# A change to a kernel

A Trainium2 kernel in Tile. Each change is traced through the code before it is run; then its result is given, and at the end why.

## The inputs

From the reference program:

~~~python
D_MODEL = 1024
BATCH = 1
SEQ = 256
DEPTH = 4
N_MIXERS = 3
RET_HEADS = 4
RET_DK = D_MODEL // RET_HEADS
RET_DV = 2 * RET_DK
RET_CHUNK = 128
GN_EPS = 1e-5
LRU_WIDTH = (5 * D_MODEL) // 4
LRU_BLOCKS = 10
LRU_BLOCK_DIM = LRU_WIDTH // LRU_BLOCKS
CONV_WIDTH = 4
LRU_C = 8.0
MLA_HEADS = 8
MLA_NOPE = 128
MLA_ROPE = 64
MLA_V = 128
MLA_Q_RANK = 384
MLA_KV_RANK = 256
ATTN_BLOCK = 128
D_FF = 4 * D_MODEL
ROPE_BASE = 10000.0
LN_EPS = 1e-5
RMS_EPS = 1e-6
ALPHA = (2.0 * DEPTH) ** 0.25
BETA = (8.0 * DEPTH) ** -0.25
N_RET = (DEPTH + 2) // 3
N_LRU = (DEPTH + 1) // 3
N_MLA = DEPTH // 3
DEPTH_2 = 1
GRID_W = 64
DILATED_GROUPS = ((128, 1), (512, 4), (2048, 16))
N_GROUPS_A = len(DILATED_GROUPS)
HEADS_PER_GROUP_A = 8
HEAD_DIM_A = 64
N_HEADS_A = N_GROUPS_A * HEADS_PER_GROUP_A
GROUP_WIDTH_A = HEADS_PER_GROUP_A * HEAD_DIM_A
A_QKV_WIDTH = 3 * N_HEADS_A * HEAD_DIM_A
BAND_BLK = 64
N_HEADS_B = 8
N_KV_B = 2
GQA_GROUP_B = N_HEADS_B // N_KV_B
HEAD_DIM_B = 128
def setup_inputs(seed=0):
    out = dict(first_inputs(seed))
    for name, value in second_inputs(seed + 1).items():
        if name != "x":
            out[name + "_2"] = value
    return out
def setup_inputs(seed=0):
    import zlib
    import numpy as np
    out = dict(_drawn_inputs(seed))
    spreads = {}
    factors = {'ret_gn_g': 8.0,
     'lru_conv_b': 8.0,
     'lru_b_a': 8.0,
     'lru_b_x': 8.0,
     'mla_q_norm': 8.0,
     'mla_kv_norm': 8.0,
     'mla_w_uq': 3.061,
     'mix_norm_2': 6.994,
     'b_gate_2': 8.0,
     'q_norm_2': 8.0,
     'k_norm_2': 8.0,
     'ffn2_norm_2': 2.87}
    for name, (base, spread) in spreads.items():
        noise = np.random.default_rng([zlib.crc32(name.encode()), seed]).standard_normal(out[name].shape)
        drawn = base * np.exp(spread * noise) if base else spread * noise
        out[name] = __import__('jax').numpy.asarray(drawn.astype(out[name].dtype))
    for name, factor in factors.items():
        out[name] = (out[name] * factor).astype(out[name].dtype)
    return out
~~~

## The kernel

This version passes the check below. Parts that the changes do not touch are left out, as marked.

~~~python
from contextlib import ExitStack
import numpy as np
import concourse.bass as bass
import concourse.tile as tile
from concourse import mybir
from concourse._compat import with_exitstack
F32 = mybir.dt.float32
F32R = mybir.dt.float32r
I32 = mybir.dt.int32
AF = mybir.ActivationFunctionType
ALU = mybir.AluOpType
AX = mybir.AxisListType
PSUM = bass.MemoryType.PSUM
DRAM = bass.MemoryType.DRAM
P = 128
S = 256
D = 1024
KD = D // P
# ... lines 19 to 27 left out
SPLIT_AHEAD = 5
# ... lines 29 to 85 left out
        for step, j in LRU_STEPS:
# ... lines 87 to 186 left out
def _consts():
# ... lines 188 to 213 left out
    for k, v in c.items():
        part = 2 if k.startswith("ax") else 1 if k in ("dec", "cmask") else 0
        off[k] = (part, sum(a.shape[1] for a in arrs[part]), v.shape[1])
        arrs[part].append(v.astype(np.float32))
    arr = [np.ascontiguousarray(np.concatenate(a, 1)) for a in arrs]
    hot = []
    for dil, odd in ((1, 0), (1, 1), (4, 0), (16, 0)):
# ... lines 221 to 224 left out
        hot.append(np.concatenate([oh.astype(np.float32),
# ... lines 226 to 230 left out
def kernel_body(ctx, tc, d, out, dbg=None):
    nc = tc.nc
    ctx.enter_context(tc.manual_schedule())
    nv, ns, ng, nt = nc.vector, nc.scalar, nc.gpsimd, nc.tensor
    const = ctx.enter_context(tc.tile_pool(name="const", bufs=1))
    rawp = ctx.enter_context(tc.tile_pool(name="rawp", bufs=RAW_BUFS))
# ... lines 237 to 240 left out
    sm = ctx.enter_context(tc.tile_pool(name="sm", bufs=4))
    accp = ctx.enter_context(tc.tile_pool(name="accp", bufs=1, space=PSUM))
    pp = ctx.enter_context(tc.tile_pool(name="pp", bufs=4, space=PSUM))
    drp = ctx.enter_context(tc.tile_pool(name="drp", bufs=1, space=DRAM))
    def stt(o, a, s, b, op0, op1):
        nv.scalar_tensor_tensor(out=o, in0=a, scalar=s, in1=b, op0=op0, op1=op1)
    def tt(o, a, b, op, eng=None):
        (eng or nv).tensor_tensor(out=o, in0=a, in1=b, op=op)
    def ts2(o, a, s1, s2, op0, op1):
        nv.tensor_scalar(out=o, in0=a, scalar1=s1, scalar2=s2, op0=op0, op1=op1)
    def ts1(o, a, s1, op0):
        nv.tensor_scalar(out=o, in0=a, scalar1=s1, scalar2=None, op0=op0)
    def act(o, i, f, **kw):
        ns.activation(out=o, in_=i, func=f, **kw)
    def mm(o, a, b, start, stop):
        nt.matmul(out=o, lhsT=a, rhs=b, start=start, stop=stop)
    MUL, ADD, SUB, MAX = ALU.mult, ALU.add, ALU.subtract, ALU.max
    def psb(name="pp"):
        return pp.tile([P, 512], F32, tag="pp", name=name)
    def split(src, h, l):
        ns.copy(out=h, in_=src)
        tt(l, src, h.bitcast(F32), SUB)
    seg_off = {}
    offs = []
    for e in STREAM:
# ... lines 266 to 272 stand in the diff
        n_split = min(n_split, st["base"] + HL_BUFS)
        while True:
            k = st["dma"]
            held = [st["split"]] + st["whole"] + [n for n, _ in st["late"] or ()]
            if k < n_dma and k - min(held) < RAW_BUFS:
                c = _width(STREAM[k])
                t = rawp.tile([P, CMAX], F32, tag="raw", name="raw")
# ... lines 280 to 294 left out
            if k in WHOLE:
                st["hl"][k] = t[:, :c]
                st["whole"].append(k)
# ... lines 298 to 300 left out
            ns.copy(out=hl[:, 0, :c], in_=t[:, :c])
            low = (hl[:, 1, :c], t[:, :c], hl[:, 0, :c].bitcast(F32), SUB)
            if st["late"] is None or k < st["soon"]:
                tt(*low)
            else:
# ... lines 306 to 311 stand in the diff
        if st["late"]:
            st["late"] = st["late"][n:]
    def low_parts(late, soon=0):
        st["soon"] = st["i"] + soon
        old, st["late"] = st["late"] or [], [] if late else None
        for k, low in old:
            if late and k >= st["soon"]:
                st["late"].append((k, low))
            else:
                tt(*low)
# ... lines 322 to 324 left out
            st["base"] = st["i"]
    def get(name):
        i = st["i"]
        e = STREAM[i]
        assert e[1] == name, (i, e, name)
# ... lines 330 to 335 stand in the diff
            return hl
        c, kk = _width(e), e[4]
        return [hl[:, n, :c].rearrange("p (k w) -> p k w", k=kk) for n in range(2)]
    def ws(ps, ch, xT, kk, c0=0, first=True, last=True):
        h, l = ch
        for k in range(kk):
            w = slice(c0, c0 + P)
            mm(ps, h[:, k, w], xT[:, k, 0, :], first and k == 0, False)
            mm(ps, h[:, k, w], xT[:, k, 1, :], False, False)
            mm(ps, l[:, k, w], xT[:, k, 0, :], False, last and k == kk - 1)
    def ws2(bank, ch, xT, kk, c0=0):
        h, l = ch
        w = slice(c0, c0 + P)
        for k in range(kk):
            mm(bank, h[:, k, w], xT[:, k], k == 0, False)
            mm(bank[:, :S], l[:, k, w], xT[:, k, 0, :], False, k == kk - 1)
    def ws2_sum(bank, o):
        nv.tensor_reduce(out=o, in_=bank.rearrange("p (a n) -> p n a", a=2), axis=AX.X, op=ADD)
    def xs(ps, ch, xT, t, k0, kk, first, last, w0=0, w=None):
# ... lines 355 to 361 left out
    def xs_front(items, xT, after=None):
        pin(True)
        low_parts(True)
        chs = [get(item[0]) for item in items]
        def part(t, c, passes):
            tok = slice(t * P, (t + 1) * P)
            _, k0, kk, outs, last = items[c]
# ... lines 369 to 373 left out
        for t in range(2):
            for c in range(len(chs)):
                part(t, c, ((0, 0), (1, 0)))
                if t == 0 and c >= len(chs) - 2:
                    yield
# ... lines 379 to 403 left out
    def down_tail(acc, get_item, n_items, perm=False):
# ... lines 405 to 407 left out
        for t in range(2):
            tok = slice(t, S, 2) if perm else slice(t * P, (t + 1) * P)
            for n in range(2):
                w = slice(n * 512, (n + 1) * 512)
                for j, (hid, (h, l)) in enumerate(items):
                    if t == 1 and n == 1 and j >= n_items - 2:
# ... lines 414 to 416 left out
                        yield acc[t]
# ... lines 418 to 421 left out
            yield acc[t]
        pin(False)
    def front(names, xT, banks, done, stops=(2, 4)):
        pin(True)
        low_parts(True)
        out = [(get(name), banks()) for name in names]
        for g in range(2):
            for n, (ch, ps) in enumerate(out):
                for k in range(4 * g, 4 * g + 4):
                    mm(ps[:, 0:S], ch[0][:, k], xT[:, k, :, 0:P], k == 0, False)
                if g == 1 and n in stops:
                    yield
        low_next(2)
        for ch, ps in out:
            for k in range(4):
                mm(ps[:, S:2 * S], ch[0][:, k], xT[:, k, :, P:S], False, False)
        for n, (ch, ps) in enumerate(out):
# ... lines 439 to 441 left out
            for k in range(KD):
                mm(v[:, :, 0], ch[1][:, k], xT[:, k, 0, :].rearrange("p (t n) -> p t n", t=2),
                   False, k == KD - 1)
            if n == len(out) - 3:
# ... lines 446 to 460 stand in the diff
            n[0] += 1
            if n[0] > 2:
                return psb("fr")
            tag = f"a0{n[0] - 1}"
# ... lines 465 to 486 left out
    nv.memset(mhalf, -0.5)
    def rsqrt(o, v, mul, add):
        n = v.shape[-1]
        e = sm.tile([P, 16], F32, tag="ve", name="ve")
        ts2(e[:, :n], v, mul, add, MUL, ADD)
        tt(o, e[:, :n], mhalf[:, :n], ALU.pow, ng)
    def to_xT(xT, y, t, halves=(0, 1)):
        for g in halves:
            if t == 0:
                ps = psb("trp")
# ... lines 497 to 503 left out
    def new_xT():
        return xtp.tile([P, KD, 2, S], F32R, tag="xT", name="xT")
# ... lines 506 to 510 left out
    def post_ln(x, acc_t, t, g, b):
        z = new_x(t)
        bs = sm.tile([P, 2, 6], F32, tag="bs", name="bs")
        for n, w in enumerate(halves):
            stt(z[:, w], x[:, w], ALPHA, acc_t[n], MUL, ADD)
            nv.bn_stats(out=bs[:, n], in_=z[:, w])
            if n == 0:
                yield
        mv = sm.tile([P, 2], F32, tag="mv", name="mv")
        nv.bn_aggr(out=mv, in_=bs)
        rs = sm.tile([P, 1], F32, tag="rs", name="rs")
        rsqrt(rs, mv[:, 1:2], 1.0, LN_EPS)
        for w in halves:
            stt(z[:, w], z[:, w], mv[:, 0:1], g[:, w], SUB, MUL)
            stt(z[:, w], z[:, w], rs, b[:, w], MUL, ADD)
        return z
    def residual(x, acc_t, t, c):
        z = new_x(t)
        for n, w in enumerate(halves):
            stt(z[:, w], acc_t[n], c, x[:, w], MUL, ADD)
            if n == 0:
                yield
        return z
    def rms_rows(x, g, t):
# ... lines 535 to 538 left out
        tt(ss[:, 0:1], ss[:, 0:1], ss[:, 1:2], ADD)
        rs = sm.tile([P, 1], F32, tag="rs", name="rs")
        rsqrt(rs, ss[:, 0:1], 1.0 / D, RMS_EPS)
        for w in halves:
            stt(o[:, w], x[:, w], rs, g[:, w], MUL, MUL)
# ... lines 544 to 554 left out
    trges = tabs.enter_context(ExitStack())
    trg = trges.enter_context(tc.tile_pool(name="trg", bufs=1, side="right"))
# ... lines 557 to 560 left out
    def positions():
        nc.gpsimd.dma_start(out=pi_, in_=d["positions"].partition_broadcast(P))
        nv.memset(rb[32:33], 1.0)
        nc.gpsimd.dma_start(out=hot, in_=d["hot"])
        nc.gpsimd.dma_start(out=rb[0:32], in_=d["rel_bias_2"])
    def angles(k):
        if k == "r":
            nv.tensor_copy(out=pf, in_=pi_)
        ang = trg.tile([P, S], F32, name="ang")
        ts1(ang, pf, C("inv" + k), MUL)
        both = []
        for f, sh in (("sin", 0.0), ("cos", 0.25)):
            n_ = trg.tile([P, S], F32, tag="n" + f, name="n" + f)
            r_ = trg.tile([P, S], F32, tag="r" + f, name="r" + f)
# ... lines 575 to 580 stand in the diff
                elif step == 1:
                    ts1(n_, n_, MAGIC, ADD)
                elif step == 2:
                    ts1(n_, n_, -MAGIC, ADD)
                elif step < 6:
                    stt(r_, n_, -(C1, C2, C3)[step - 3], ang if step == 3 else r_, MUL, ADD)
                elif step == 6:
                    ts2(r_, r_, float(np.pi / 2) * (sh > 0), PI, ADD, ALU.min)
                elif step == 7:
                    ts1(r_, r_, -PI, MAX)
                else:
                    act(o, r_, AF.Sin)
        if k == "m":
            ts1(sins, trig["sinm"], C("sgn"), MUL)
    def gate_tables():
        ab = trg.tile([P, 10], F32, name="ab")
        ex = trg.tile([P, 10], F32, name="ex")
        s_ = trg.tile([P, 10], F32, name="s_")
        q_ = trg.tile([P, 10], F32, name="q_")
        po = trg.tile([P, 10], F32, name="po")
        lam = V("lru_lam", 0, 10)
        ts1(ab, lam, -1.0, MUL)
        tt(ab, ab, lam, MAX)
        act(ex, ab, AF.Exp, scale=-1.0)
        ts1(s_, ex, 2.0, ADD)
        nv.reciprocal(out=s_, in_=s_)
        tt(s_, s_, ex, MUL)
        tt(q_, s_, s_, MUL)
        nv.memset(po, 1.0 / 17)
        for n in (15, 13, 11, 9, 7, 5, 3, 1):
            tt(po, po, q_, MUL)
            ts1(po, po, 1.0 / n, ADD)
        tt(po, po, s_, MUL)
        ts2(ab, lam, -1.0, 0.0, MUL, MAX)
        ts1(po, po, 4.0, MUL)
        stt(sp2, ab, 2.0, po, MUL, ADD)
        ts1(spn, sp2, -2.0, MUL)
        ts1(hb[:, 0], V("lru_b_a", 0, 10), 0.5, MUL)
        ts1(hb[:, 1], V("lru_b_x", 0, 10), 0.5, MUL)
# ... lines 620 to 633 stand in the diff
        with tc.tile_pool(name="mlpp", bufs=5) as mp:
            hid = {}
            def evac(j, src):
                r = mp.tile([P, 2, S], F32, tag="r", name="r", bufs=2)
                h = mp.tile([P, 2, 2, S], F32R, tag="h", name="h")
                act(r, src, AF.Relu)
                act(r, r, AF.Square)
                split(r, h[:, :, 0], h[:, :, 1])
                hid[j - 1], hid[j] = h[:, 0], h[:, 1]
            sums = {}
            def done(j, ps):
                if j % 2 == 0:
# ... lines 646 to 652 stand in the diff
                if hook:
                    hook(j)
                if j < nf:
                    ch = get("mlp_w1")
                    ps = psb()
                    ws2(ps, ch, xT, KD)
                    if j % 2 == 0:
# ... lines 660 to 666 stand in the diff
                    for t in range(2):
                        down(acc, t, hid[c], ch, c == 0, False, perm)
            yield from down_tail(acc, lambda j: (hid[nf - tail + j], get("mlp_w2")), tail, perm)
    def ret(j, xT):
        with tc.tile_pool(name="retp", bufs=2) as rp:
            hd = {}
            def rope(a, nm):
# ... lines 674 to 676 left out
                tt(b, a, sin[:, None, :].to_broadcast([P, 2, S]), MUL)
                tt(a, a, cos[:, None, :].to_broadcast([P, 2, S]), MUL)
                tt(o[:, 0], a[:, 0], b[:, 1], SUB)
                tt(o[:, 1], a[:, 1], b[:, 0], ADD)
                return o
            def qk(h, nm, mid=None):
                a = rp.tile([P, 512], F32, tag="ra", name="ra", bufs=1)
                a = a.rearrange("p (c n) -> p c n", c=2)
                for c in range(2):
                    ps = psb()
                    ws2(ps, get("ret_w_in"), xT, KD)
                    ws2_sum(ps, a[:, c])
# ... lines 689 to 691 left out
            def vg(h, nm, mid=None, ps=None, c0=0):
                ps = ps or [psb() for _ in range(2)]
                for c in range(c0, 4):
                    ch = get("ret_w_in")
# ... lines 696 to 700 left out
            def vg_out(h, nm, ps):
# ... lines 702 to 705 left out
                for t in range(2):
                    if nm == "v":
                        split(ps[t], o[:, t, 0], o[:, t, 1])
                    else:
                        act(o[:, t], ps[t], AF.Tanh, scale=0.5)
                        stt(o[:, t], o[:, t], 1.0, ps[t], ADD, MUL)
                hd[h, nm] = o
            def st_a(h):
                q, k = hd.pop((h, "q")), hd.pop((h, "k"))
                ps = psb()
# ... lines 716 to 720 left out
                tt(s_, ps[:, :384], C("dec", h * 384, 384), MUL)
# ... lines 722 to 724 left out
            def st_b(h):
# ... lines 726 to 728 left out
                for t in range(2):
                    ps = psb()
# ... lines 731 to 801 left out
    def lru(xT):
        with tc.tile_pool(name="lrup", bufs=2) as lp:
            rec, gate, uvs, yTs, half, parts, xcs = {}, {}, {}, {}, {}, {}, {}
            def conv(j, xc):
                wab = lp.tile([P, 2, 2, P], F32, tag="wab", name="wab")
                nc.gpsimd.dma_start(out=wab, in_=d["lru_wab"][j])
                uc = lp.tile([P, 2, S], F32, tag="uc", name="uc", bufs=3)
                for w in range(3, -1, -1):
                    for c in range(2):
                        b, n = 2 * j + c, 3 - w
                        cw, o = V("lru_conv_w", 10 * w + b), uc[:, c, n:]
                        if n == 0:
                            act(o, xc[:, c], AF.Identity, scale=cw, bias=V("lru_conv_b", b))
                        else:
                            stt(o, xc[:, c, :S - n], cw, o, MUL, ADD)
                uvs[j] = (wab, uc)
            def gelu_a(j, g):
                g2 = lp.tile([P, 2, S], F32, tag="g2", name="g2", bufs=3)
                act(g2, g, AF.Square, scale=float(np.sqrt(0.044715)))
                stt(g2, g2, 1.0, g, ADD, MUL)
                half[j] = g2, g
            def gelu_b(j):
                g2, g = half.pop(j)
                act(g2, g2, AF.Tanh, scale=float(np.sqrt(2 / np.pi)))
                stt(g2, g2, 1.0, g, ADD, MUL)
                gate[j] = g2
            def step_c(j):
                wab, uc = uvs.pop(j)
                th = lp.tile([P, 2, 2, S], F32, tag="th", name="th")
                for n in range(2):
                    pg = psb().rearrange("p (c n) -> p c n", c=2)
                    for c in range(2):
                        mm(pg[:, c], wab[:, c, n], uc[:, c], True, True)
                    for c in range(2):
                        b = 2 * j + c
                        act(th[:, n, c], pg[:, c], AF.Tanh, scale=0.5, bias=hb[:, n, b:b + 1])
                u = lp.tile([P, 2, S], F32, tag="u", name="u")
                e = lp.tile([P, 2, S], F32, tag="e", name="e")
                for c in range(2):
                    b = slice(2 * j + c, 2 * j + c + 1)
                    act(u[:, c], th[:, 0, c], AF.Tanh, scale=sp2[:, b], bias=sp2[:, b])
                    act(e[:, c], th[:, 0, c], AF.Exp, scale=spn[:, b], bias=spn[:, b])
                act(e, e, AF.Copy, scale=0.5, bias=0.5)
                parts[j] = [uc, th, u, e]
            def step_s(j):
                s_ = lp.tile([P, 2, S], F32, tag="s_", name="s_")
                act(s_, parts[j][2], AF.Sqrt)
                parts[j].append(s_)
            def step_d(j):
                uc, th, u, e, s_ = parts.pop(j)
                b_ = lp.tile([P, 2, S], F32, tag="b_", name="b_", bufs=1)
                stt(b_, th[:, 1], 1.0, uc, ADD, MUL)
                stt(u, u, 1.0, e, ADD, MUL)
                tt(b_, b_, s_, MUL)
                stt(e, u, 2.0, e, SUB, MUL)
                tt(b_, b_, e, MUL)
                ts2(e, e, -2.0, -1.0, MUL, ADD)
                hh = lp.tile([P, 2, S], F32, tag="hh", name="hh", bufs=3)
                for c in range(2):
                    nv.tensor_tensor_scan(out=hh[:, c], data0=e[:, c], data1=b_[:, c],
                                          initial=0.0, op0=MUL, op1=ADD)
                rec[j] = hh
            def finish(j):
                hh = rec.pop(j)
                stt(hh, hh, -0.5, gate.pop(j), MUL, MUL)
                if j in LRU_WHOLE:
                    yTs[j] = hh
                    return
# ... lines 870 to 876 stand in the diff
                    xcs[j // 2] = lp.tile([P, 2, S], F32, tag="xc", name="xc")
                front_sum(ps, gs[:, c] if j == 1 else xcs[j // 2][:, c])
                if c == j == 1:
                    gelu_a(0, gs)
            yield from front(["lru_w_in"] * 6, xT, front_banks(), done)
            acc = acc_new()
            for step, j in LRU_STEPS[3:-2]:
# ... lines 884 to 899 stand in the diff
                        ch = get("lru_w_o")
                        for t in range(2):
                            if j in LRU_WHOLE:
                                for n in range(2):
# ... lines 904 to 907 left out
                        st["whole"] = st["whole"][j in LRU_WHOLE:]
                elif step == "V":
                    conv(j, xcs.pop(j))
                else:
                    {"C": step_c, "S": step_s, "D": step_d, "F": finish, "g": gelu_b}[step](j)
            yield from down_tail(acc, lambda j: (yTs[3 + j // 2][:, j % 2], get("lru_w_o")), 4)
    def mla(xT):
        scale = 192.0 ** -0.5
        with tc.tile_pool(name="mlap", bufs=2) as ap:
            pcs = [[psb() for _ in range(2)] for _ in range(2)]
# ... lines 918 to 922 left out
            def chain(t):
# ... lines 924 to 931 left out
                nv.tensor_copy(out=a, in_=pe[:, None, :].to_broadcast([P, 2, 64]))
                b = cn[:, 6].rearrange("p (r n) -> p r n", r=2)
                nv.tensor_copy(out=b[:, :, 0:32], in_=pe[:, None, 32:64].to_broadcast([P, 2, 32]))
                nv.tensor_copy(out=b[:, :, 32:64], in_=pe[:, None, 0:32].to_broadcast([P, 2, 32]))
                ts1(ss[:, 0:1], ss[:, 0:1], 256.0 / 384.0, MUL)
                rsqrt(rs, ss, 1.0 / 256, RMS_EPS)
                for o, ps, n, g in ((cn[:, 4:6], pk[:, :256], 1, gr[:, 3:5]),
                                    (cn[:, 0:3], pq[:, :384], 0, gr[:, 0:3])):
                    stt(o.rearrange("p k n -> p (k n)"), ps, rs[:, n:n + 1],
                        g.rearrange("p k n -> p (k n)"), MUL, MUL)
                cns.append(cn)
            def after(t):
                chain(t)
                st["ahead"] = MLA_AHEAD[t]
                pump(st["i"])
            st["ahead"] = 0
            qs, ks = ([[(p[n][:, :w], 0, w)] for p in pcs] for n, w in ((0, 384), (1, 320)))
            yield from xs_front(
# ... lines 950 to 954 left out
            for t in range(2):
                tok = slice(t * P, (t + 1) * P)
                for cc, k in (((4, 5, 3, 6), 3), ((0, 1, 2), 0)):
                    ps = psb("trp")
# ... lines 959 to 1016 left out
            def st_s(h):
# ... lines 1018 to 1025 left out
                tt(s_, ps[:, :384], C("cmask"), ADD)
                mx = sm.tile([P, 2], F32, tag="mx", name="mx")
                nv.tensor_reduce(out=mx[:, 0:1], in_=s_[:, 0:P], axis=AX.X, op=MAX)
                nv.tensor_reduce(out=mx[:, 1:2], in_=s_[:, P:384], axis=AX.X, op=MAX)
                ts1(mx, mx, -scale, MUL)
                sums = sm.tile([P, 2], F32, tag="sums", name="sums")
                act(s_[:, 0:P], s_[:, 0:P], AF.Exp, scale=scale, bias=mx[:, 0:1],
                    accum_out=sums[:, 0:1])
                act(s_[:, P:384], s_[:, P:384], AF.Exp, scale=scale, bias=mx[:, 1:2],
                    accum_out=sums[:, 1:2])
                hd[h, "s"] = (s_, sums)
            def st_n(h):
                s_, sums = hd[h, "s"]
                nv.reciprocal(out=sums, in_=sums)
                ts1(s_[:, 0:P], s_[:, 0:P], sums[:, 0:1], MUL)
                ts1(s_[:, P:384], s_[:, P:384], sums[:, 1:2], MUL)
            def st_t(h):
                s_, _ = hd.pop((h, "s"))
                ps = psb("trp")
# ... lines 1045 to 1047 left out
                ns.copy(out=pT, in_=ps[:, :384])
                hd[h, "pT"] = pT
            def st_v(h):
                pT, v = hd.pop((h, "pT")), hd.pop((h, "v"))
                ps = psb()
# ... lines 1053 to 1057 left out
            for u, n in MLA_STEPS:
# ... lines 1059 to 1061 left out
                elif u == "o":
                    if not acc:
                        acc = acc_new()
                    ch = get("mla_w_o")
# ... lines 1066 to 1069 left out
            yield from down_tail(acc, lambda c: (oT[:, 4 + c], get("mla_w_o")), 4)
    def ffn(seg, xT):
# ... lines 1072 to 1075 left out
        with tc.tile_pool(name="ffnp", bufs=8) as mp:
            hid = {}
            def evac(j, a, b):
                r = mp.tile([P, S], F32, tag="r", name="r", bufs=2)
                h = mp.tile([P, 2, S], F32R, tag="h", name="h")
                act(r, a, AF.Tanh, scale=0.5)
                stt(r, r, 1.0, a, ADD, MUL)
                tt(r, r, b, MUL)
                split(r, h[:, 0], h[:, 1])
                hid[j] = h
            sums = {}
            def done(n, ps):
                if n % 2 == 0:
# ... lines 1089 to 1095 stand in the diff
            for j in range(FRONT // 2, nf + lag):
                if j < nf:
                    su = mp.tile([P, 2, S], F32, tag="su", name="su", bufs=2)
                    for n in range(2):
# ... lines 1100 to 1106 stand in the diff
                if c < nf - tail:
                    ch = get(w[2])
                    for t in range(2):
                        down(acc, t, hid[c], ch, c == 0, False)
            yield from down_tail(acc, lambda j: (hid[nf - tail + j], get(w[2])), tail)
    bd = drp.tile([4, 8, 256], F32, name="bd")
    def bias_vectors():
# ... lines 1114 to 1119 stand in the diff
                nc.gpsimd.dma_start(out=bd[n], in_=bv[:, n * 256:(n + 1) * 256])
    def mix(xT, bd):
        with ExitStack() as es:
            mp = es.enter_context(tc.tile_pool(name="mixp", bufs=1))
            oTB = mp.tile([P, 8, 2, S], F32R, name="oTB")
# ... lines 1125 to 1128 left out
            bp = bes.enter_context(tc.tile_pool(name="mixb", bufs=1, side="right"))
# ... lines 1130 to 1134 left out
            for n, nm in enumerate(("q_norm_2", "k_norm_2")):
# ... lines 1136 to 1139 left out
                tt(rt[:, n, 0], ca, gb[:, None, :].to_broadcast([P, 2, P]), MUL)
                for a in range(2):
                    tt(rt[:, n, 1, :, a::2], sa[:, :, a::2],
# ... lines 1143 to 1147 left out
            def nrope_in(pss, w):
                parts = []
                for ps in pss:
                    q = wp.tile([P, 512], F32, tag="bq", name="bq", bufs=4)
                    r = wp.tile([P, 512], F32, tag="pe", name="br", bufs=4)
                    ns.copy(out=q[:, :w], in_=ps[:, :w])
                    act(r[:, :w], ps[:, :w], AF.Square)
                    parts.append((q, r))
                return parts
            def nrope(parts, nh, n):
                w = nh * P
                rss = []
                for q, r in parts:
                    ss = sm.tile([P, 4], F32, tag="ss4", name="ss4")
                    rs = sm.tile([P, 4], F32, tag="rs4", name="rs4")
                    nv.tensor_reduce(out=ss[:, :nh], axis=AX.X, op=ADD,
                                     in_=r[:, :w].rearrange("p (h n) -> p h n", h=nh))
                    rsqrt(rs[:, :nh], ss[:, :nh], 1.0 / P, RMS_EPS)
                    rss.append(rs)
                for t, (q, r) in enumerate(parts):
                    qv, rv = (o[:, :w].rearrange("p (h n) -> p h n", h=nh) for o in (q, r))
                    tt(qv, qv, rss[t][:, :nh, None].to_broadcast([P, nh, P]), MUL)
                    for a in range(2):
                        tt(rv[:, :, a::2], qv[:, :, 1 - a::2],
                           rt[:, n, 1, t, None, a::2].to_broadcast([P, nh, 64]), MUL)
                    tt(qv, qv, rt[:, n, 0, t, None, :].to_broadcast([P, nh, P]), MUL)
                    tt(q[:, :w], q[:, :w], r[:, :w], ADD)
            def bproj(n, c, ps):
                ch = get("w_in_2")
                for t in range(2):
                    xs(ps[t], ch, xT, t, 2 * c, 2, c == 0, c == 3)
            def bproj_in(n, ps):
                if n == 2:
                    for t in range(2):
                        ns.copy(out=vB[:, t], in_=ps[t][:, 256:512])
                return nrope_in(ps, 512 if n < 2 else 256)
            def btr(n, t):
                nh = 4 if n < 2 else 2
                o = hd["bo", n][t][0]
                pt = psb("trp")
# ... lines 1188 to 1190 left out
                ns.copy(out=dst[:, :, t * P:(t + 1) * P],
# ... lines 1192 to 1197 left out
            def b_s(h):
# ... lines 1199 to 1203 left out
                nv.tensor_reduce(out=mx, in_=ps.rearrange("p (t n) -> p t n", t=2), axis=AX.X,
# ... lines 1205 to 1207 left out
                su = sm.tile([P, 2], F32, tag="sums", name="sums")
                for t in range(2):
                    w = slice(t * S, (t + 1) * S)
                    act(e[:, w], ps[:, w], AF.Exp, scale=scB, bias=mx[:, t:t + 1],
                        accum_out=su[:, t:t + 1])
                hd["e", "b", h] = (e, su)
            def b_n(h):
                e, su = hd["e", "b", h]
                nv.reciprocal(out=su, in_=su)
                for t in range(2):
                    w = slice(t * S, (t + 1) * S)
                    ts1(e[:, w], e[:, w], su[:, t:t + 1], MUL)
            def b_t(h):
                e, su = hd.pop(("e", "b", h))
# ... lines 1222 to 1227 left out
                ns.copy(out=pT, in_=pt)
# ... lines 1229 to 1243 left out
                    nc.gpsimd.dma_start(out=tb[:, :, n], in_=src)
                return (tb, wp.tile([P, 2, 3, S], F32, tag="aqk", name="aqk"),
                        wp.tile([P, 2, 384], F32, tag="av", name="av"))
            def aproj_qk(p, g, c):
                if (c, g) == (0, 0):
# ... lines 1249 to 1263 stand in the diff
                ps = hd["v"]
                ch = get("w_in_2")
                for t in range(2):
                    xs(ps[t][:, :384], ch, xT, t, 2 * c, 2, c == 0, c == 3)
                if c == 3:
                    for t in range(2):
                        ns.copy(out=hd["a", p][2][:, t], in_=ps[t][:, :384])
            order = {0: ((1, 0), (2, 0), (0, 0), (0, 1)), 1: ((0, 0), (1, 1), (2, 1), (0, 1))}
            def a_s(p, hh, t):
                tb, qk, v = hd["a", p]
# ... lines 1274 to 1276 left out
                for n, (g, kt) in enumerate(order[t]):
                    mm(ps[:, n * P:(n + 1) * P], qk[r, 0, g, tok],
                       qk[r, 1, g, kt * P:(kt + 1) * P], True, True)
                e = wp.tile([P, 512], F32, tag="pe", name="pe", bufs=4)
                tab = tb[:, hh].rearrange("p a n -> p (a n)")[:, (1 - t) * P:(5 - t) * P]
                tt(e, ps, tab, ADD)
                mx = sm.tile([P, 1], F32, tag="mx1", name="mx1")
                nv.tensor_reduce(out=mx, in_=e, axis=AX.X, op=MAX, negate=True)
                su = sm.tile([P, 1], F32, tag="sums1", name="sums1")
                act(e, e, AF.Exp, bias=mx, accum_out=su)
                hd["e", "a", p, hh, t] = (e, su)
            def a_n(*k):
                e, su = hd[("e", "a") + k]
                nv.reciprocal(out=su, in_=su)
                ts1(e, e, su, MUL)
            def a_t(*k):
                e, su = hd.pop(("e", "a") + k)
# ... lines 1294 to 1297 left out
                ns.copy(out=pT.rearrange("p (a n) -> p a n", a=4)[:, :, ::-1],
# ... lines 1299 to 1314 left out
            ps = {n: [psb() for _ in range(2)] for n in (0, 2)}
            yield from xs_front([("w_in_2", 2 * (n % 4), 2, [[(b, 0, 512)] for b in
# ... lines 1317 to 1319 left out
            th = m = None
            for u, *k in MIX_STEPS:
# ... lines 1322 to 1328 left out
                elif u == "j":
                    if n == 0:
                        ps[1] = [psb() for _ in range(2)]
                    bproj(1, n, ps[1])
                elif u == "I":
                    hd["in", n] = bproj_in(n, ps.pop(n))
                elif u == "R":
                    hd["bo", n] = hd.pop(("in", n))
                    nrope(hd["bo", n], 4 if n < 2 else 2, n // 2)
                elif u == "X":
                    for t in range(2):
                        btr(n, t)
                elif u in "qk":
                    aproj_qk(n, k[0], "qk".index(u))
                elif u == "v":
                    aproj_v(n, k[0])
                elif u == "g":
                    if th is None:
                        bes.close()
                        bp = bes.enter_context(tc.tile_pool(name="mixg", bufs=1, side="right"))
                        th = bp.tile([P, 16, S], F32, name="thg")
# ... lines 1350 to 1360 stand in the diff
                    if u == "B":
                        ws(ps["m", n][:, 1], get("w_branch_b_2"), oTB, 8)
                    else:
                        ws(ps["m", n][:, 0], get("w_branch_a_2"), oTA, 4)
                    if n not in hd:
                        hd[n] = u
                        continue
                    if m is None:
                        wes.close()
# ... lines 1370 to 1374 left out
                    stt(a, th[:, n], 1.0, pm[:, 0], ADD, MUL)
                    stt(b, th[:, 8 + n], 1.0, pm[:, 1], ADD, MUL)
                    tt(a, a, b, ADD)
                    split(a, m[:, n, 0], m[:, n, 1])
            acc = acc_new()
            for c in range(4):
                ch = get("w_out_2")
                for t in range(2):
                    down(acc, t, m[:, c], ch, c == 0, False)
            yield from down_tail(acc, lambda c: (m[:, 4 + c], get("w_out_2")), 4)
# ... lines 1385 to 1388 left out
    def boundary(prev, fin, nxt):
        def rest(f):
            while True:
                try:
                    next(f)
                except StopIteration as e:
                    return e.value
        f = fin(0, next(prev))
        next(f)
        low_next(1)
        y0 = rest(f)
        xT = new_xT()
        f = fin(1, next(prev))
        next(f)
        to_xT(xT, y0, 0, (0,))
        next(prev)
        to_xT(xT, y0, 0, (1,))
        next(prev)
        next(prev, None)
        g = nxt(xT)
        next(g)
        y1 = rest(f)
        to_xT(xT, y1, 1, (0,))
        next(g)
        to_xT(xT, y1, 1, (1,))
        return g
    def ln(i, n):
        g, b = rows("ln_g", (i, n), gbp, "gB"), rows("ln_b", (i, n), tabp, "bB")
        def fin(t, a):
            x[t] = yield from post_ln(x[t], a, t, g, b)
            return x[t]
        return fin
    def ln_rms(i, n, name):
        last = ln(i, n)
        g = rows(name, (0,), tabp, "gC")
        def fin(t, a):
            return rms_rows((yield from last(t, a)), g, t)
        return fin
    def rms(name, c):
        g = rows(name, (0,), gbp, "gB")
        def fin(t, a):
            x[t] = yield from residual(x[t], a, t, c)
# ... lines 1431 to 1433 left out
             lambda xT: mlp(2, xT), lambda xT: ret(1, xT), lambda xT: mlp(3, xT, True)]
    st["ahead"] = 1
    pump(0)
    st["ahead"] = SPLIT_AHEAD
# ... lines 1438 to 1444 stand in the diff
        tap("mf"[i % 2] + str(i // 2))
    xd = drp.tile([S, D], F32, name="xd")
    for t in range(2):
        nc.gpsimd.dma_start(out=xd[t * P:(t + 1) * P, :], in_=x[t])
# ... lines 1449 to 1453 left out
    tabs.close()
# ... lines 1455 to 1459 left out
    for t in range(2):
        a = next(g)
        y = new_x(t)
        ss = sm.tile([P, 2], F32, tag="ss", name="ss")
        for n, w in enumerate(halves):
            stt(x[t][:, w], a[n], 0.25, x[t][:, w], MUL, ADD)
            act(a[n], x[t][:, w], AF.Square, accum_out=ss[:, n:n + 1])
            tt(y[:, w], x[t][:, w], gf[:, w], MUL)
            if t == 1 and n == 0:
                next(g)
                next(g)
        tt(ss[:, 0:1], ss[:, 0:1], ss[:, 1:2], ADD)
# ... lines 1472 to 1474 left out
        act(y[:, halves[1]], y[:, halves[1]], AF.Copy, scale=rs)
        for w in halves:
            nc.sync.dma_start(out=out[t:S:2, w], in_=y[:, w])
    next(g, None)
# ... lines 1479 to 1482 left out
def pack(inputs):
    w = {s: [] for s in SEGS}
    src = {}
    for seg, name, layer, r0, kk, runs in STREAM:
# ... lines 1487 to 1493 left out
        w[seg].append(a.reshape(kk, P, -1).transpose(1, 0, 2).reshape(-1))
# ... lines 1495 to 1524 left out
~~~

## The check

Each version is built for the chip and then run in the instruction-level simulator with its race detector on. The run must end, and the outputs must be finite and agree with the reference within bounds. A version can fail by a data race, a semaphore race, a deadlock, NaN or inf, wrong values, a read of memory that it has not written, or a refusal by the build. The simulator fills memory that was never written with NaN and refuses most reads of bytes that still belong to an earlier tile. Tile gives a tile its slot at its first write; tiles of one tag take their slots in the order in which the code first writes them, while other ready work may be reordered; a deadlock over slots is found when the kernel is built. The race detector takes semaphore waits and drains, with what follows from them, as order. Queue order serves between TensorE's matmuls and transposes, except in the row-tile case below; on another engine it does not order a compute instruction's write after an earlier compute instruction's read, whatever the distance. It also counts as data races, when nothing orders them, two engines on one PSUM bank and 32-partition quadrant, reads included; two matmuls from different row tiles of one tiling mode into one bank and quadrant; and two Pool instructions in which different Q7 cores both read or both write the same 16 partitions, the cores being counted from each operand's start partition. A wait on an engine's compute instruction covers its earlier compute instructions. Most reads of SBUF or PSUM bytes last written under another tensor's name are refused, padding included.

## Change 1, to the kernel above

~~~diff
--- before.py
+++ after.py
@@ -266,7 +266,7 @@
         offs.append(seg_off.get(e[0], 0))
         seg_off[e[0]] = offs[-1] + P * _width(e)
     st = {"i": 0, "dma": 0, "split": 0, "base": 0, "pin": False, "raw": {}, "hl": {},
-          "late": None, "soon": 0, "whole": [], "ahead": SPLIT_AHEAD}
+          "late": None, "soon": 0, "whole": [], "ahead": SPLIT_AHEAD, "then": []}
     NS = len(STREAM)
     def pump(i):
         n_dma, n_split = min(i + DMA_AHEAD, NS), min(i + st["ahead"], NS)
@@ -306,6 +306,12 @@
                 st["late"].append((k, low))
             st["hl"][k] = hl
             st["split"] += 1
+    def then(f, *a):
+        st["then"].append((f, a))
+    def flush():
+        old, st["then"] = st["then"], []
+        for f, a in old:
+            f(*a)
     def low_next(n):
         for _, low in (st["late"] or ())[:n]:
             tt(*low)
@@ -330,6 +336,7 @@
         if not st["pin"]:
             st["base"] = i
         pump(i + 1)
+        flush()
         st["i"] += 1
         hl = st["hl"].pop(i)
         if i in WHOLE:
@@ -446,15 +453,14 @@
                 low_parts(False)
             else:
                 low_next(1)
+            flush()
             done(n, ps)
             st["base"] += 1
             pump(st["i"])
         pin(False)
     def front_sum(ps, o):
-        v = ps.rearrange("p (t a n) -> p t a n", t=2, a=2)
-        o = o.rearrange("p (t n) -> p t n", t=2)
-        ns.copy(out=o, in_=v[:, :, 1])
-        tt(o, v[:, :, 0], o, ADD)
+        nv.tensor_reduce(out=o.rearrange("p (t n) -> p t n", t=2),
+                         in_=ps.rearrange("p (t a n) -> p t n a", t=2, a=2), axis=AX.X, op=ADD)
     def front_banks():
         n = [0]
         def bank():
@@ -575,6 +581,7 @@
             trig[f + k] = tabp.tile([P, S], F32, name=f + k)
             both.append((n_, r_, sh, trig[f + k]))
         for step in range(9):
+            yield
             for n_, r_, sh, o in both:
                 if step == 0:
                     ts2(n_, ang, float(1 / (2 * np.pi)), sh, MUL, ADD)
@@ -620,14 +627,16 @@
     positions()
     xT0 = new_xT()
     to_xT(xT0, x[0], 0)
+    def tables():
+        yield from angles("m")
+        yield
+        gate_tables()
+        yield from bias_vectors()
+        trges.close()
+    early_steps = tables()
     def early(j):
-        if j == 10:
-            angles("m")
-        elif j == 14:
-            gate_tables()
-        elif j == 18:
-            bias_vectors()
-            trges.close()
+        if j >= 10:
+            next(early_steps, None)
     def mlp(i, xT, perm=False, hook=None):
         nf = DFF // P
         tail = TAIL["mlp", i]
@@ -646,7 +655,7 @@
                     sums[0] = mp.tile([P, 2, S], F32, tag="su", name="su", bufs=2)
                 front_sum(ps, sums[0][:, j % 2])
                 if j % 2 == 1:
-                    evac(j, sums[0])
+                    then(evac, j, sums[0])
             yield from front(["mlp_w1"] * FRONT, xT, front_banks(), done)
             acc = acc_new()
             for j in range(FRONT, nf + MLP_LAG):
@@ -660,7 +669,7 @@
                         su = mp.tile([P, 2, S], F32, tag="su", name="su", bufs=2)
                     ws2_sum(ps, su[:, j % 2])
                     if j % 2 == 1:
-                        evac(j, su)
+                        then(evac, j, su)
                 c = j - MLP_LAG
                 if 0 <= c < nf - tail:
                     ch = get("mlp_w2")
@@ -870,7 +879,7 @@
                 yT = lp.tile([P, 2, 2, S], F32R, tag="yT", name="yT", bufs=3)
                 split(hh, yT[:, :, 0], yT[:, :, 1])
                 yTs[j] = yT
-            gs = lp.tile([P, 2, S], F32, tag="gs", name="gs")
+            gs = lp.tile([P, 2, S], F32, tag="gs", name="gs", bufs=1)
             def done(n, ps):
                 j, c = n // 2, n % 2
                 if c == 0 and j != 1:
@@ -884,16 +893,13 @@
                 j = int(j)
                 pump(st["i"] + 2)
                 if step in "RG":
-                    tag = "gs" if step == "G" else "xc"
-                    su = lp.tile([P, 2, S], F32, tag=tag, name=tag)
+                    ps = psb().rearrange("p (c n) -> p c n", c=2)
                     for c in range(2):
-                        ps = psb()
-                        ws2(ps, get("lru_w_in"), xT, KD)
-                        ws2_sum(ps, su[:, c])
+                        ws(ps[:, c], get("lru_w_in"), xT, KD)
                     if step == "G":
-                        gelu_a(j, su)
+                        gelu_a(j, ps)
                     else:
-                        xcs[j] = su
+                        xcs[j] = ps
                 elif step == "W":
                     yT = yTs.pop(j)
                     for c in range(2):
@@ -1089,7 +1095,7 @@
                     sums[0] = mp.tile([P, 2, S], F32, tag="su", name="su", bufs=2)
                 front_sum(ps, sums[0][:, n % 2])
                 if n % 2 == 1:
-                    evac(n // 2, sums[0][:, 0], sums[0][:, 1])
+                    then(evac, n // 2, sums[0][:, 0], sums[0][:, 1])
             yield from front([w[k % 2] for k in range(FRONT)], xT, front_banks(), done,
                              (4, 5) if seg == 1 else (3, 4))
             acc = acc_new()
@@ -1100,7 +1106,7 @@
                         ps = psb()
                         ws2(ps, get(w[n]), xT, KD)
                         ws2_sum(ps, su[:, n])
-                    evac(j, su[:, 0], su[:, 1])
+                    then(evac, j, su[:, 0], su[:, 1])
                 c = j - lag
                 if c < 0:
                     continue
@@ -1114,6 +1120,7 @@
         with tc.tile_pool(name="bvp", bufs=1, side="right") as bp:
             bv = bp.tile([8, 1024], F32, name="bv")
             for n, g in enumerate((0, 0, 1, 2)):
+                yield
                 ps = psb()
                 mm(ps[:8, :256], rb[:, g * 8:g * 8 + 8], hot[:, n * 256:(n + 1) * 256], True, True)
                 ns.copy(out=bv[:, n * 256:(n + 1) * 256], in_=ps[:8, :256])
@@ -1249,15 +1256,12 @@
                     hd["a", p] = bias_rows(p)
                 qk = hd["a", p][1]
                 ps = psb()
-                ws2(ps, get("w_in_2"), xT, KD)
+                ws(ps[:, :S], get("w_in_2"), xT, KD)
                 if c == 0:
                     o = qk[:, c, g].rearrange("p (t n) -> p t n", t=2)[:, :, ::-1]
-                    v = ps.rearrange("p (a t n) -> p a t n", a=2, t=2)
-                    act(o, v[:, 1], AF.Copy, scale=0.125)
-                    stt(o, v[:, 0], 0.125, o, MUL, ADD)
+                    act(o, ps[:, :S].rearrange("p (t n) -> p t n", t=2), AF.Copy, scale=0.125)
                 else:
-                    ns.copy(out=qk[:, c, g], in_=ps[:, S:])
-                    tt(qk[:, c, g], ps[:, :S], qk[:, c, g], ADD)
+                    ns.copy(out=qk[:, c, g], in_=ps[:, :S])
             def aproj_v(p, c):
                 if c == 0:
                     hd["v"] = [psb() for _ in range(2)]
@@ -1350,11 +1354,12 @@
                         hbg = bp.tile([P, 16], F32, name="hbg")
                         ts1(hbg, V("b_gate_2", 0, 16), 0.5, MUL)
                     b = k[0]
-                    pg = psb()
-                    ws2(pg, get("w_in_2"), xT, KD)
-                    o = th[:, 8 * b + n]
-                    ws2_sum(pg, o)
-                    act(o, o, AF.Tanh, scale=0.5, bias=hbg[:, 8 * b + n:8 * b + n + 1])
+                    if b == 0:
+                        ps["g"] = psb().rearrange("p (c n) -> p c n", c=2)
+                    ws(ps["g"][:, b], get("w_in_2"), xT, KD)
+                    for c in range(2 * b):
+                        act(th[:, 8 * c + n], ps["g"][:, c], AF.Tanh, scale=0.5,
+                            bias=hbg[:, 8 * c + n:8 * c + n + 1])
                 else:
                     if ("m", n) not in ps:
                         ps["m", n] = psb().rearrange("p (c n) -> p c n", c=2)
@@ -1438,7 +1443,8 @@
     consts(tabp, 1, nc.sync)
     to_xT(xT0, x[1], 1)
     pump(0)
-    angles("r")
+    for _ in angles("r"):
+        pass
     g = order[0](xT0)
     for i in range(7):
         g = boundary(g, ln(i // 2, i % 2), order[i + 1])
~~~

### Trace

1. The hunks in order.
 - `st` gains `"then": []`.
 - New `then` and `flush` hold and run deferred calls.
 - `get` calls `flush()` after `pump(i + 1)`.
 - `front` calls `flush()` before `done`. `front_sum` becomes one `tensor_reduce` from a PSUM bank.
 - `angles` becomes a generator with a `yield` per step.
 - `early` advances `tables()` once per call from j = 10, through trg, bvp, `bd` and one pp bank per bias step.
 - `mlp` defers `evac` (tags su, r, h) in the front and in the loop.
 - `lru`: gs gets bufs=1. The R and G steps put both halves in one pp bank and keep the bank as `xcs[j]` or as the gelu input.
 - `ffn` defers `evac`, and `bias_vectors` yields per n.
 - `aproj_qk` uses half a bank with `ws` and one ScalarE copy.
 - The gate step keeps `ps["g"]` from b = 0 to b = 1.
 - `angles("r")` is drained by a loop.

2. `front_sum`. The matmuls write `ps[:, 0:S]` from `xT[:, k, :, 0:P]`, which is t = 0 with a then n. `ps[:, S:2*S]` holds t = 1. The view `"p (t a n) -> p t n a"` gives [P, 2, 128, 2], and reducing X sums a. The output is [P, 2, 128]. VectorE has one PSUM input and an SBUF output, which the Trainium skill allows. The old code computed the same sum, high part plus low part. Closed by the view itself.

3. Could a deferred `evac` read `su` after it is overwritten? In the mlp front, j = 1 queues `evac(1, sums[0])`. Before n = 2, `flush()` runs it, and only then does `done` allocate the next su. The last front evac waits for the loop's `ch = get("mlp_w1")`, which flushes before the next su is written. The arguments are bound when queued, so rebinding `sums[0]` does no harm. Closed.

4. Could `hid[c]` be looked up too early? In the mlp loop the order is `ch = get("mlp_w2")`, then `down(acc, t, hid[c], ...)`, so the flush comes first. ffn has the same order with `get(w[2])`. In `down_tail` the lambda builds `(hid[nf - tail + j], get(...))`, which evaluates `hid` first. The last pair of mlp, 30 and 31, is queued at j = 31. If no w2 chunk is fetched in that iteration, the pair is still pending when the tail starts. The first lambda asks for `hid[32 - tail]`. With tail at 3 or more that is at most 29, already made, and its `get` then flushes 30 and 31. In ffn only `hid[nf-1]` can be pending, and a tail of 2 or more is enough. The TAIL table is in left-out lines. `j >= n_items - 2` in `down_tail` fits tails above 2. No printed line breaks it.

5. Does deferral turn slot waits round? `flush` in `get` comes after `pump(i + 1)`, whose splits write an hl slot bounded by `st["base"] + HL_BUFS`. The matmuls that free that slot were written earlier and read `hid` entries whose evacs were emitted earlier, by step 4. The h ring of 5 is also entered later than before, never earlier, while the downs that free it keep their place. Every wait still points backward. The evac takes no PSUM bank and calls no `get`, so no re-entry occurs. Closed.

6. `tables()` by hand. j = 10 enters `angles("m")`, allocates its tiles and stops before step 0. j = 11 to 18 run steps 0 to 7. j = 19 runs step 8 (the Sin calls) and `sins`, then stops at the extra yield. j = 20 runs `gate_tables` and enters `bias_vectors`, which opens bvp and stops at n = 0. j = 21, 22, 23 run n = 0, 1, 2. j = 24 runs n = 3, closes bvp, then `trges.close()`. `nf` is 4096/128 = 32 and the loop passes 31, so fifteen calls fit. bvp opens after trg on the right side and closes first, so the stack order holds. The mlp loop opens no pool in between. `next(early_steps, None)` absorbs the end. Each n reads rb and hot, loaded in `positions()`. Closed.

7. LRU front. The front makes n = 0..5, so j is 0, 1, 2: xcs[0], gs, xcs[1]. gs is allocated once and no loop step uses the tag any more, so bufs=1 is enough. The xc tag keeps bufs=2 for exactly two tiles. Closed.

8. LRU R/G. `ws(ps[:, 0])` runs 24 matmuls and ends before `ws(ps[:, 1])` starts with start=True. By the Trainium skill's PSUM page that start clears the bank's written bits but not its data. Half 0 is complete and needs no more accumulation, so it stays right. The tile is 2 × 256 fp32 = 2 KiB, one bank.

9. Who reads it? `conv` has ScalarE read `xc[:, c]` and VectorE `stt(o, xc[:, c, :S - n], cw, o)`: one PSUM input, the other in SBUF. Might the ScalarE read of half 1 meet the VectorE read of half 0 in one bank? That would be a collision, but Tile orders two engines on one bank of a tensor, reads too. `gelu_a` and `gelu_b` have g2 in SBUF and g in PSUM, again one PSUM input.

10. How long is the bank held? pp has four slots under one tag. R holds one until V, G one until `gelu_b`, and `step_c` takes two, each read at once. A deadlock would need a fourth further pp tile first written between G and its g, or between R and its V. One G bank, one R bank and one C pair come to four exactly. LRU_STEPS is in left-out lines, so this distance cannot be counted. The former code took two banks per R or G, now one, so the ring advances more slowly.

11. `aproj_qk`: 24 matmuls into `ps[:, :S]`, then one ScalarE read. For c = 0 the output is the same reversed view [P, 2, 128] as before, scaled by 0.125. For c = 1 it is a plain copy. The columns of the bank that are never written are not read. Closed.

12. Gates. b = 0 makes `ps["g"]` and `range(0)` issues no activation. b = 1 fills half 1 and `range(2)` writes `th[:, n]` and `th[:, 8 + n]` with biases n and 8 + n, as before. This needs (n, 0) to be followed by (n, 1), with at most three other pp tiles held at once between. MIX_STEPS is left out. `th` is first read in the branch part as `th[:, n]` and `th[:, 8 + n]`, and a pair order fits that. The key "g" does not clash with 0, 1, 2 or ("m", n).

13. `ws` adds the same three products as `ws2` plus its sum, in fp32, so only rounding moves. `for _ in angles("r")` drains all nine steps before `order[0]` reads the tables.

14. Weighing. No printed line gives a certain fault. The riskiest new access is the PSUM bank held from G to `gelu_b` or from R to `conv`: its data survive the second group's start, and its readers have one PSUM input each. The residual danger is a slot cycle in pp through unseen step orders, in LRU or at the gates. The forecast is a pass, with deadlock as the chief alternative.

Verdict before the run: it passes the check (chance of passing: 77 in 100).

### Result

The version passed the check. It also gave the right result on a Trainium2 chip.

## Why change 1 passed

A near version deadlocked:

~~~text
DeadlockException: Deadlock detected!
Tile su_11779 (needed by I-11780, InstTensorReduce from kernel.py::461) is waiting for a slot of tag 'su' (without tag= or offset=, a tile's tag is its name) of pool 'ffnp' (bufs=2); all of that tag's slots are held by su_11696, su_11737.
Tile pp_11867 (needed by I-11880, InstMatmult from kernel.py::256) is waiting for a slot of tag 'pp' (without tag= or offset=, a tile's tag is its name) of pool 'pp' (bufs=4); all of that tag's slots are held by fr_11567, fr_11568, pp_11799, pp_11843.
[cut]
~~~

From that version to this one:

~~~diff
--- before.py
+++ after.py
@@ -454,4 +454,5 @@
             else:
                 low_next(1)
+            flush()
             done(n, ps)
             st["base"] += 1
~~~

The riskiest place is the `su` ring in `front`. `front` calls `get` for all its chunks before the first `done`, so the flush inside `get` cannot run an `evac` queued by `then` during the `done` calls. In `ffn`, `done` makes a new `su` at every even n, from a tag with `bufs=2`. Without the added `flush()`, n = 1 and n = 3 only queue their evacs. The third `su`, at n = 4, then needs a slot whose last reader is written later in the code.

The near version's message shows this: `su_11779`, needed by an InstTensorReduce, waits while `su_11696` and `su_11737` hold both slots of `ffnp`. The reduce is the one in `front_sum`. The `pp` wait, with `fr_11567` and `fr_11568` among the holders, is likely the same stall seen from the banks.

With `flush()` before `done(n, ps)`, the evac of n = 1 is written before `done(2, ...)`, so it precedes the third `su`, and the wait points backward. The check's text gives the order: tiles of one tag are first written in code order, and a deadlock over slots is found at build. Later code is not always stuck, since ready work on other engines may still go ahead. In `ffn`, though, `evac` reads `su` with the VectorE calls `stt(r, r, 1.0, a, ADD, MUL)` and `tt(r, r, b, MUL)`, which the near version writes after the VectorE reduce that waits for the slot; that they cannot pass it is inferred from the message.

The trace in hindsight. The forecast was right. Step 3 decided it: "Before n = 2, `flush()` runs it" names the protecting line, but the step treats the danger as an overwritten `su`. The slot cycle that the near version met is not worked out. Step 5 asks about slot waits yet follows only `get`, the hl slots and the h ring, not the two `su` slots inside `front`. Steps 4, 10 and 12 rested on left-out lines: the TAIL table, LRU_STEPS and MIX_STEPS. The pass settles those doubts for this version: neither the held LRU banks nor `ps["g"]` closes a slot cycle, and the pending `hid` entries are made in time.

To carry over. When the last reads of a ring's tile are deferred to a queue, check that a flush is written before the ring comes round to that slot, above all in a loop like `front` whose `get` calls all come first.
